# A change to a kernel

A Trainium2 kernel in Tile. Each change is traced through the code before it is run; then its result is given, and at the end why.

## The inputs

From the reference program:

~~~python
D_MODEL = 1024
BATCH = 1
SEQ = 512
DEPTH = 2
CTX_LEN = 256
GRID_W = 64
D_MIX = D_MODEL
W_ATTN = D_MIX // 4
W_FOURIER = D_MIX // 4
W_CONV = D_MIX // 4
W_POOL = D_MIX // 4
HEAD_DIM = 64
N_Q_HEADS = W_ATTN // HEAD_DIM
N_KV_HEADS = 2
Q_PER_KV = N_Q_HEADS // N_KV_HEADS
N_FOURIER_HEADS = 4
FOURIER_HEAD_DIM = W_FOURIER // N_FOURIER_HEADS
CONV_WIDTH = 31
POOL_WINDOWS = (2, 4, 8, 16)
POOL_GROUP = W_POOL // len(POOL_WINDOWS)
D_FF = -(-(8 * D_MODEL) // (3 * 256)) * 256
ROPE_THETA = 10000.0
Q_BLOCK = 128
EPS = 1e-6
ATTN_SCALE = HEAD_DIM ** -0.5
OFF_Q = 0
OFF_K = OFF_Q + N_Q_HEADS * HEAD_DIM
OFF_V = OFF_K + N_KV_HEADS * HEAD_DIM
OFF_F = OFF_V + N_KV_HEADS * HEAD_DIM
OFF_C = OFF_F + W_FOURIER
OFF_P = OFF_C + 2 * W_CONV
D_IN = OFF_P + W_POOL
kernel_name = 'hymba_style_fourier_conv_pool_gqa_dit_block'
_drawn_inputs = setup_inputs
def setup_inputs(seed: int = 0) -> dict:
    key = jax.random.key(seed)
    ks = jax.random.split(key, 24)
    f32 = jnp.float32
    L = DEPTH
    D = D_MODEL
    def nrm(k, shape, scale):
        return jax.random.normal(k, shape, f32) * scale
    return {
        'x': nrm(ks[0], (BATCH, SEQ, D), 1.0),
        'c': nrm(ks[1], (BATCH, D), 1.0),
        'ctx': nrm(ks[2], (BATCH, CTX_LEN, D), 1.0),
        'c_ctx': nrm(ks[3], (D,), 1.0),
        'w_mod': nrm(ks[4], (L, D, 6 * D), D ** -0.5),
        'b_mod': nrm(ks[5], (L, 6 * D), 0.02),
        'g_norm1': 1.0 + nrm(ks[6], (L, D), 0.02),
        'g_norm2': 1.0 + nrm(ks[7], (L, D), 0.02),
        'w_in': nrm(ks[8], (L, D, D_IN), D ** -0.5),
        'q_norm_g': 1.0 + nrm(ks[9], (L, HEAD_DIM), 0.02),
        'k_norm_g': 1.0 + nrm(ks[10], (L, HEAD_DIM), 0.02),
        'w_fourier': nrm(ks[11], (L, W_FOURIER, W_FOURIER), W_FOURIER ** -0.5),
        'conv_dw_w': nrm(ks[12], (L, CONV_WIDTH, W_CONV), CONV_WIDTH ** -0.5),
        'conv_dw_b': nrm(ks[13], (L, W_CONV), 0.02),
        'conv_ln_g': 1.0 + nrm(ks[14], (L, W_CONV), 0.02),
        'conv_ln_b': nrm(ks[15], (L, W_CONV), 0.02),
        'w_conv_pw': nrm(ks[16], (L, W_CONV, W_CONV), W_CONV ** -0.5),
        'w_pool': nrm(ks[17], (L, len(POOL_WINDOWS), POOL_GROUP, POOL_GROUP), POOL_GROUP ** -0.5),
        'pool_scale': 1.0 + nrm(ks[18], (L, W_POOL), 0.02),
        'w_out': nrm(ks[19], (L, D_MIX, D), D_MIX ** -0.5),
        'w_ffn_in': nrm(ks[20], (L, D, 2 * D_FF), D ** -0.5),
        'w_ffn_out': nrm(ks[21], (L, D_FF, D), D_FF ** -0.5),
    }
def setup_inputs(seed=0):
    import zlib
    import numpy as np
    out = dict(_drawn_inputs(seed))
    spreads = {}
    factors = {'ctx': 3.567,
     'g_norm1': 4.925,
     'g_norm2': 9.386,
     'q_norm_g': 8.0,
     'k_norm_g': 8.0,
     'conv_dw_b': 45.33,
     'conv_ln_g': 64.0,
     'conv_ln_b': 64.0,
     'pool_scale': 7.619}
    for name, (base, spread) in spreads.items():
        noise = np.random.default_rng([zlib.crc32(name.encode()), seed]).standard_normal(out[name].shape)
        drawn = base * np.exp(spread * noise) if base else spread * noise
        out[name] = __import__('jax').numpy.asarray(drawn.astype(out[name].dtype))
    for name, factor in factors.items():
        out[name] = (out[name] * factor).astype(out[name].dtype)
    return out
~~~

## The kernel

This version passes the check below. Parts that the changes do not touch are left out, as marked.

~~~python
import math
from collections import namedtuple
from contextlib import ExitStack
import numpy as np
import concourse.bass as bass
import concourse.tile as tile
from concourse import mybir
from concourse._compat import with_exitstack
from concourse.masks import make_identity
F32 = mybir.dt.float32
F32R = mybir.dt.float32r
AF = mybir.ActivationFunctionType
ALU = mybir.AluOpType
AX = mybir.AxisListType
PSUM = bass.MemoryType.PSUM
P = 128
NL, NC = 512, 256
T = NL + NC
D = 1024
KD = D // P
DEPTH = 2
HD = 64
NQ, NKV = 4, 2
CONVW = 31
PADC = CONVW // 2
DFF = 2816
NF = DFF // P
WINDOWS = (2, 4, 8, 16)
EPS = 1e-6
OFF_K, OFF_F, OFF_C, OFF_P, D_IN = 256, 512, 768, 1280, 1536
LAT, CTX = slice(0, NL), slice(NL, T)
V_G1, V_G2, V_BM, V_DB, V_LG, V_LB, V_PS, V_TAP, V_QG, V_KG, NV = \
    0, 8, 16, 64, 66, 68, 70, 72, 134, 198, 262
Pace = namedtuple("Pace", "early taps0 step0 taps side fill share side_n")
PACE = (Pace(3, 6, 1, 2, 4, 3.0, 0.7, 10), Pace(3, 6, 1, 2, 2, 3.0, 0.3, 8))
@with_exitstack
def kernel_body(ctx: ExitStack, tc: tile.TileContext, xT, ctxT, vec, cst, dft,
                                w_mod, w_in, w_fourier, w_conv_pw, w_pool, w_out, w_ffn_in,
                                w_ffn_out, outT):
    nc = tc.nc
    dve, act, pool, pe = nc.vector, nc.scalar, nc.gpsimd, nc.tensor
    cp = ctx.enter_context(tc.tile_pool(name="cp", bufs=1))
    up = ctx.enter_context(tc.tile_pool(name="up", bufs=1))
    alp = ctx.enter_context(tc.tile_pool(name="alp", bufs=16))
    acp = ctx.enter_context(tc.tile_pool(name="acp", bufs=16))
    wp = ctx.enter_context(tc.tile_pool(name="wp", bufs=15))
    dp = ctx.enter_context(tc.tile_pool(name="dp", bufs=1, space=bass.MemoryType.DRAM))
    pp = ctx.enter_context(tc.tile_pool(name="pp", bufs=2, space=PSUM))
    sp = ctx.enter_context(tc.tile_pool(name="sp", bufs=2))
    tags = {f"x{k}": (768, 1) for k in range(KD)}
    tags.update(g0=(816, 1), g1=(816, 1), c0=(784, 1), c1=(784, 1), a0=(768, 1), a1=(784, 1), u0=(768, 1), u1=(768, 1),
                b0=(792, 1), b1=(792, 1), pr=(784, 3), t=(792, 4), qt=(512, 3))
    def U(name, tag, dt=F32):
        w, n = tags[tag]
        return up.tile([P, w], dt, tag=tag, name=name, bufs=n)
    def AL(name, dt=F32R):
        return alp.tile([P, NL], dt, tag="al", name=name)
    def W(name, dt=F32R):
        return wp.tile([P, 1024], dt, tag="w", name=name)
    def RAW(name):
        return W(name, F32)
    flip = [0]
    def PT(name):
        return pp.tile([P, 512], F32, tag="pt", name=name)
    def PF(name):
        return pp.tile([P, 512], F32, tag="pf", name=name)
    def PA(name):
        flip[0] ^= 1
        return (PT, PF)[flip[0]](name)
    def PB(name):
        return pp.tile([P, 1024], F32, tag="pb", name=name)
    def S(name):
        return sp.tile([P, 256 if name == "me" else 32], F32, tag=name, name=name, bufs={"st": 4}.get(name))
    def b32(ap):
        return ap.bitcast(F32)
    def sub_lo(eng, out, full, hi):
        eng.tensor_tensor(out=out, in0=full, in1=b32(hi), op=ALU.subtract)
    vt = cp.tile([P, DEPTH * NV + 16], F32, name="vt")
    act.dma_start(out=vt, in_=vec)
    cs = cp.tile([P, cst.shape[1]], F32, name="cs")
    ident = cp.tile([P, P], F32, name="ident")
    make_identity(nc, ident)
    sel = cp.tile([P, 2], F32, name="sel")
# ... lines 84 to 86 left out
    ones = cp.tile([P, P], F32, name="ones")
    pool.memset(ones, 1.0)
    epst = cp.tile([P, 1], F32, name="epst")
# ... lines 90 to 95 left out
    invw = cs[:, 800:802]
    def vcol(l, off, n=1):
        return vt[:, l * NV + off:l * NV + off + n]
    act.dma_start(out=cs, in_=cst)
    x = [None] * KD
    xsp = dp.tile([KD, P, NL], F32, name="xsp")
    def load_x(k, lat, ctx_=None):
        x[k] = U(f"x{k}", f"x{k}")
        nc.sync.dma_start(out=x[k][:, LAT], in_=lat[k])
        if ctx_ is not None:
            nc.sync.dma_start(out=x[k][:, CTX], in_=ctx_[k])
    scp = cp.tile([P, KD, 32], F32, name="scp")
# ... lines 108 to 110 left out
    modT = [cp.tile([P, 48, 2], F32, name=f"mod{l}") for l in range(DEPTH)]
    aT = [cp.tile([P, 2, KD, 2], F32, name=f"a{l}") for l in range(DEPTH)]
    rtab = [cp.tile([P, 4, HD], F32, name=f"rt{i}") for i in range(4)]
    gsw = [cp.tile([P, 4, HD], F32, name="gs")] * DEPTH
    def behind(i, j):
        tc.add_manual_dep(i.ins, j.ins.name, mybir.DependencyInfo(
            mybir.DependencyClass.NoSync, mybir.DependencyReason.DATA), reason="order")
    gate = [None]
    last_pe = [None]
    def mm(*a, **kw):
        i = last_pe[0] = pe.matmul(*a, **kw)
        if gate[0] is not None:
            behind(i, gate[0])
            gate[0] = None
    def tr(*a):
        i = last_pe[0] = pe.transpose(*a)
        if gate[0] is not None:
            behind(i, gate[0])
            gate[0] = None
    def chain(*gs):
        for g in gs:
            yield from g
    queue, ready = [], {}
    lo_eng = [dve]
    def split(raw, n, name):
        hi, lo = W(name + "h"), W(name + "l")
        act.copy(out=hi[:, :n], in_=raw[:, :n])
        sub_lo(lo_eng[0], lo[:, :n], raw[:, :n], hi[:, :n])
        return hi, lo
    def load(src, name, n=1024):
        raw = RAW(name)
        nc.sync.dma_start(out=raw[:, :n].rearrange("p (a b) -> p a b", b=src.shape[2]), in_=src)
        return split(raw, n, name)
    def rows(ap):
        return ap.rearrange("(k p) c -> p k c", p=P)
    def load_small(l):
        raw = RAW("sm")
        nc.sync.dma_start(out=raw[:, 0:512].rearrange("p (a b) -> p a b", a=2), in_=rows(w_conv_pw[l]))
        pool.memset(raw[:, 512:768], 0.0)
        for g in range(4):
            b, h = g // 2, g % 2
            nc.sync.dma_start(out=raw[64 * h:64 * h + 64, 512 + 128 * b + 64 * h:512 + 128 * b + 64 * h + 64],
                              in_=w_pool[l, g])
        return split(raw, 768, "sm")
    def load_fold(l):
        raw = W("wf", F32)
        nc.sync.dma_start(out=raw[:, 0:512].rearrange("p (a b) -> p a b", a=2), in_=rows(w_fourier[l]))
        hi, lo = W("fwh"), W("fwl")
        for i, bd in enumerate((cosbd, sinbd)):
            ps = PF("fold")
            for b in range(2):
                mm(ps[:, 256 * b:256 * b + 256], bd, raw[:, 256 * b:256 * b + 256], start=True, stop=True)
            act.copy(out=hi[:, 512 * i:512 * i + 512], in_=ps)
            sub_lo(dve, lo[:, 512 * i:512 * i + 512], ps, hi[:, 512 * i:512 * i + 512])
        return hi, lo
    def load_dft(l):
        raw = RAW("dft")
        nc.sync.dma_start(out=raw, in_=dft)
        return split(raw, 1024, "dft")
    for l in range(DEPTH):
        wi = w_in[l]
        for nm, c0, c1 in (("c", OFF_C, OFF_P), ("qkv", 0, OFF_F)):
            for kp in range(4):
                queue.append(((nm, l, kp), lambda wi=wi, kp=kp, c0=c0, c1=c1: load(rows(wi[256 * kp:256 * kp + 256, c0:c1]), "wi")))
        for b in range(2):
            queue.append((("p", l, b), lambda wi=wi, b=b: load(rows(wi[:, OFF_P + 128 * b:OFF_P + 128 * b + 128]), "wi")))
        for h in range(2):
            queue.append((("u", l, h), lambda wi=wi, h=h: load(rows(wi[512 * h:512 * h + 512, OFF_F:OFF_C]), "wi")))
        queue.append((("sm", l), lambda l=l: load_small(l)))
        queue.append((("dft", l), lambda l=l: load_dft(l)))
        queue.append((("fold", l), lambda l=l: load_fold(l)))
        for m in range(KD):
            queue.append((("o", l, m), lambda l=l, m=m: load(rows(w_out[l][:, 128 * m:128 * m + 128]), "wo")))
        def fa(c, l=l):
            queue.append((("fa", l, c), lambda: load(rows(w_ffn_in[l][:, 128 * c:128 * c + 128]), "fa")))
            queue.append((("fg", l, c), lambda: load(rows(w_ffn_in[l][:, DFF + 128 * c:DFF + 128 * c + 128]), "fg")))
        def fo(c, l=l):
            queue.append((("fo", l, c), lambda: load(rows(w_ffn_out[l][128 * c:128 * c + 128, :]), "fo")))
        for s in range(NF // 2):
            fa(2 * s)
# ... lines 191 to 199 left out
    def fetch(key, more=0):
        if not order:
            order.update({k: i for i, (k, _) in enumerate(queue)})
        while issued[0] < min(order[key] + 1 + more, len(queue)):
            k, f = queue[issued[0]]
            issued[0] += 1
            ready[k] = f()
    def need(key):
        fetch(key, ahead[0])
        return ready.pop(key)
    def mm3(out, wh, wl, xh, xl, first, last):
        mm(out, wh, xh, start=first, stop=False)
        mm(out, wh, xl, start=False, stop=False)
        mm(out, wl, xh, start=False, stop=last)
    def scaled_gain(l, i, k0, k1):
        sc = modT[l][:, 8 + 24 * i + k0:8 + 24 * i + k1, :]
        g = vcol(l, (V_G1, V_G2)[i] + k0, k1 - k0).unsqueeze(2).to_broadcast([P, k1 - k0, 2])
        dve.scalar_tensor_tensor(out=aT[l][:, i, k0:k1, :], in0=sc, scalar=1.0, in1=g, op0=ALU.add, op1=ALU.mult)
    def mod_pairs(l, q0, q1, mix=True):
        def fetch_w(q):
            raws = []
            for k in range(0, KD if q < q1 else 0, 4 if mix else 3):
                raw = W("wm", F32) if mix else U("wm", "pr")
                n = min(KD - k, 4 if mix else 3)
                nc.sync.dma_start(out=raw[:, 0:256 * n].rearrange("p (k c) -> p k c", k=n),
                                  in_=rows(w_mod[l, P * k:P * k + P * n, 256 * q:256 * q + 256]))
                raws += [raw[:, 256 * i:256 * i + 256] for i in range(n)]
            return raws
        def finish(q, me):
            ps = PF("mods")
            for c in range(2):
                tr(ps[:, 128 * c:128 * c + 128], me[:, 128 * c:128 * c + 128], ident)
            m2 = modT[l][:, 2 * q:2 * q + 2, :]
            dve.tensor_reduce(out=m2, in_=ps[:, 0:256].rearrange("p (c g w) -> p c w g", c=2, g=4)[:, :, 0:2, :], axis=AX.X, op=ALU.add)
            dve.tensor_tensor(out=m2, in0=m2, in1=vcol(l, V_BM + 2 * q, 2).unsqueeze(2).to_broadcast([P, 2, 2]), op=ALU.add)
            if q // 4 in (1, 4):
                scaled_gain(l, q // 12, 2 * q % 8, 2 * q % 8 + 2)
# ... lines 237 to 277 left out
        ps = PF("mods")
# ... lines 279 to 286 left out
    class Norm:
        def __init__(self, nm, direct=KD - 2):
            self.direct = direct
            if direct:
                self.acc = [U(f"acc{nm}{i}", f"a{i}") for i in range(2)]
            self.seen = set()
            self.R = {}
            self.ps = {}
            self.late = []
            self.applied = set()
# ... lines 297 to 319 left out
        def rstd(self, sl):
# ... lines 321 to 329 left out
            R = U("R", "pr")
# ... lines 331 to 333 left out
        def apply(self, l, i, k, sl, s, A):
# ... lines 335 to 338 left out
            R = self.R[sl.start]
# ... lines 340 to 347 left out
    class Acts:
        def __init__(self, nm, ctx_=True):
            self.lt = [[AL(f"{nm}{i}{k}") for k in range(KD)] for i in "hl"]
            self.ct = [[acp.tile([P, NC], F32R, tag="ac", name=f"{nm}c{i}{k}") for k in range(KD)] for i in "hl"] if ctx_ else None
        def at(self, i, k, sl):
            if sl.start >= NL:
                return self.ct[i][k][:, sl.start - NL:sl.stop - NL]
            return self.lt[i][k][:, sl]
        def h(self, k, sl):
            return self.at(0, k, sl)
        def l(self, k, sl):
            return self.at(1, k, sl)
    def rope_tables(l):
        for i, (off, f) in enumerate(((V_QG, 1.0), (V_KG, HD ** -0.5))):
# ... lines 362 to 369 left out
            pool.tensor_tensor(out=rtab[2 * i + 1], in0=ropes, in1=gs[:, 2 * i + 1:2 * i + 2, :].to_broadcast([P, 4, HD]), op=ALU.mult)
    def head_norm(t, ng, w):
        sq = U("hsq", "t")
        act.activation(out=sq[:, :w], in_=t[:, :w], func=AF.Square)
        r = S("hs")
        dve.tensor_reduce(out=r[:, 0:ng], in_=sq[:, :w].rearrange("p (g d) -> p g d", d=HD), axis=AX.X, op=ALU.add)
        r2 = S("hs2")
        act.activation(out=r2[:, 0:ng], in_=r[:, 0:ng], func=AF.Sqrt, scale=1.0 / HD, bias=epst)
        r3 = S("hs3")
        dve.reciprocal(out=r3[:, 0:ng], in_=r2[:, 0:ng])
        v = t[:, :w].rearrange("p (g d) -> p g d", d=HD)
        dve.tensor_tensor(out=v, in0=v, in1=r3[:, 0:ng].unsqueeze(2).to_broadcast([P, ng, HD]), op=ALU.mult)
    def rope(t, na, nh, a0, i):
        w = na * nh * HD
        t2 = U("rp", "t")
        T1 = rtab[2 * i][:, a0:a0 + na, :].unsqueeze(2).to_broadcast([P, na, nh, HD])
        v = t[:, 0:w].rearrange("p (a h d) -> p a h d", a=na, h=nh)
        vp = t[:, 0:w].rearrange("p (a h f t) -> p a h f t", a=na, h=nh, t=2)
        op = t2[:, 0:w].rearrange("p (a h f t) -> p a h f t", a=na, h=nh, t=2)
        T2 = rtab[2 * i + 1][:, a0:a0 + na, :].rearrange("p a (f t) -> p a f t", t=2)
        for e in range(2):
            dve.tensor_tensor(out=op[:, :, :, :, e], in0=vp[:, :, :, :, 1 - e],
                              in1=T2[:, :, :, e].unsqueeze(2).to_broadcast([P, na, nh, HD // 2]), op=ALU.mult)
        dve.tensor_tensor(out=v, in0=v, in1=T1, op=ALU.mult)
        dve.tensor_tensor(out=t[:, 0:w], in0=t[:, 0:w], in1=t2[:, 0:w], op=ALU.add)
    def ctx_gain(t, c0, n, i, l):
        v = t[:, c0:c0 + n * HD].rearrange("p (g d) -> p g d", d=HD)
        dve.tensor_tensor(out=v, in0=v, in1=gsw[l][:, 2 * i:2 * i + 1, :].to_broadcast([P, n, HD]), op=ALU.mult)
    def mix_phase(l, norm, A, filler):
        pace = PACE[l]
        last = l == DEPTH - 1
        NCH = 4 if last else 6
        streams = [LAT] if last else [LAT, CTX]
        lo_eng[0] = pool
        A = A or Acts("xn")
# ... lines 405 to 435 left out
        cacc = [U(f"ca{b}", f"c{b}") for b in range(2)]
        def tap(b, j):
            return vcol(l, V_TAP + CONVW * b + j)
# ... lines 439 to 451 left out
        def side_taps():
            for j in range(pace.side_n):
                if j == 0:
                    act.activation(out=cacc[1][:, :cwid], in_=glu[1][:, 0:cwid], func=AF.Identity, scale=tap(1, 0), bias=vcol(l, V_DB + 1))
                else:
                    m = U("prod", "a1")
                    act.activation(out=m[:, :cwid], in_=glu[1][:, j:j + cwid], func=AF.Copy, scale=tap(1, j))
                    pool.tensor_tensor(out=cacc[1][:, :cwid], in0=cacc[1][:, :cwid], in1=m[:, :cwid], op=ALU.add)
                yield
        tdone = [False]
        taps, side = conv_taps(), side_taps()
        def pull(n):
            for _ in range(n):
                next(taps, None)
        ksb = U("ksb", "a0")
        qsb = [U(f"q{j}", f"x{6 + j}") for j in range(2)]
        vsb = U("vsb", "x4")
        def qpos(i):
            return (i // 2, (i % 2) * 256) if i < 4 else (i - 4, 512)
        wqs = [need(("qkv", l, kp)) for kp in range(4)]
        for i in (4, 5, 0, 1, 2, 3):
            sl, s = (LAT, 0) if i < 4 else (CTX, 1)
            c0 = 256 if last and s else 0
            ps = PA("qkv")
            t = slice(P * i, P * i + P)
            for k in range(KD):
                norm.apply(l, 0, k, sl, s, A)
                wh, wl = wqs[k // 2]
                c = slice((k % 2) * 512 + c0, (k % 2) * 512 + 512)
                mm(ps[:, c0:512], A.h(k, t), wh[:, c], start=k == 0, stop=False)
                mm(ps[:, c0:512], A.h(k, t), wl[:, c], start=False, stop=False)
                mm(ps[:, c0:512], A.l(k, t), wh[:, c], start=False, stop=k == KD - 1)
            act.copy(out=ksb[:, 128 * i:128 * i + 128], in_=ps[:, 256:384])
            act.copy(out=vsb[:, 128 * i:128 * i + 128], in_=ps[:, 384:512])
            if i < NCH:
                j, o = qpos(i)
                act.copy(out=qsb[j][:, o:o + 256], in_=ps[:, 0:256])
            pull(pace.early)
        def token_major(nm, chunks, sink, PS=PA):
            ws = [need((nm, l, 0)), need((nm, l, 1))]
            for i in chunks:
                ps = PS(nm)
                t = slice(P * i, P * i + P)
                for k in range(KD):
                    wh, wl = ws[k // 4]
                    c = slice((k % 4) * 256, (k % 4) * 256 + 256)
                    mm(ps[:, 0:256], A.h(k, t), wh[:, c], start=k == 0, stop=False)
                    mm(ps[:, 0:256], A.h(k, t), wl[:, c], start=False, stop=False)
                    mm(ps[:, 0:256], A.l(k, t), wh[:, c], start=False, stop=k == KD - 1)
                sink(i, ps)
                yield 2.6
        head_norm(ksb, 12, 768)
        rope(ksb, 4, 2, 0, 1)
        ctx_gain(ksb, 512, 4, 1, l)
        qw = 512 if last else 768
        for j in range(2):
            head_norm(qsb[j], qw // HD, qw)
            if not last:
                ctx_gain(qsb[j], 512, 4, 0, l)
            rope(qsb[j], 2, 4, 2 * j, 0)
        K1 = [U(f"K1{h}", f"x{h}", F32R) for h in range(NKV)]
        K2 = [U(f"K2{h}", f"x{2 + h}", F32R) for h in range(NKV)]
        stk = []
        for j in range(2):
            sh, slo = U(f"ksh{j}", "t", F32R), U(f"ksl{j}", "t", F32R)
            src = ksb[:, 384 * j:384 * j + 384].rearrange("p (g d) -> p g d", d=HD).unsqueeze(2).to_broadcast([P, 6, 2, HD])
            act.copy(out=sh[:, 0:768].rearrange("p (g s d) -> p g s d", g=6, s=2), in_=src)
            dve.tensor_tensor(out=slo[:, 0:768].rearrange("p (g s d) -> p g s d", g=6, s=2), in0=src,
                              in1=b32(sh[:, 0:768]).rearrange("p (g s d) -> p g s d", g=6, s=2), op=ALU.subtract)
            stk.append((sh, slo))
        for h in range(NKV):
            for w, dst in ((0, K1[h]), (1, K2[h])):
                ps = PB("kT")
                for i in range(6):
                    o = ((i % 3) * 2 + h) * 128
                    tr(ps[:, P * i:P * i + P], b32(stk[i // 3][w][:, o:o + 128]), ident)
                act.copy(out=dst[:, 0:768], in_=ps[:, 0:768])
        usb = [U(f"us{j}", f"u{j}") for j in range(2)]
        def u_at(i):
            j, o = (i // 2, 256 * (i % 2)) if i < 4 else (i - 4, 512)
            return usb[j][:, o:o + 256]
        ubs = [U(f"ub{b}", f"b{b}") for b in range(2)]
        M = Acts("mx", ctx_=not last)
        zw = 528 if last else 792
        yw = 512 if last else 776
        ys = {}
        def pool_prep(b):
            ub = ubs[b]
            cur, half = ub, 1
            sums = {}
            for st in range(2 * b + 2):
                nxt = U("ps", "t")
                lo = 64 if st == 2 * b + 1 else 0
                w = zw - 2 * half + 1
                pool.tensor_tensor(out=nxt[lo:, 0:w], in0=cur[lo:, 0:w], in1=cur[lo:, half:half + w], op=ALU.add)
                half *= 2
                sums[half] = nxt
                cur = nxt
            y = U("py", "t")
            for h in range(2):
                win = WINDOWS[2 * b + h]
                sm = sums[win]
                pr = slice(64 * h, 64 * h + 64)
                o = 8 - win // 2
                for base, n in ((o, 512), (o + 520, 256))[:1 if last else 2]:
                    e = sm[pr, base:base + n].rearrange("p (s j) -> p s j", j=8)
                    e = e[:, 0:n // 8:n // 8 - 1, :]
                    pool.tensor_tensor(out=e, in0=e, in1=edge[pr, b], op=ALU.mult)
                dve.scalar_tensor_tensor(out=y[pr, 0:yw], in0=sm[pr, o:o + yw], scalar=invw[pr, b:b + 1],
                                         in1=ub[pr, 8:8 + yw], op0=ALU.mult, op1=ALU.subtract)
            yh, yl = U("pyh", "t", F32R), U("pyl", "t", F32R)
            act.copy(out=yh[:, :yw], in_=y[:, :yw])
            sub_lo(dve, yl[:, :yw], y[:, :yw], yh[:, :yw])
            ys[b] = yh, yl
        def pool_cols():
            for b in range(2):
                wh, wl = need(("p", l, b))
                ub = ubs[b]
                for p0 in ((0, 520) if last else (0, 520, 784)):
                    pool.memset(ub[:, p0:p0 + 8], 0.0)
                for sl, o in zip(streams, (8, 528)):
                    ps = PF("pp")
                    n = sl.stop - sl.start
                    for k in range(KD):
                        if k == 4:
                            yield 0.005 * n
                        mm3(ps[:, :n], wh[:, P * k:P * k + P], wl[:, P * k:P * k + P], A.h(k, sl), A.l(k, sl), k == 0, k == KD - 1)
                    act.copy(out=ub[:, o:o + n], in_=ps[:, :n])
                    if sl is streams[-1]:
                        pool_prep(b)
                    yield 0.005 * n
        smw = []
        def pool_mix():
            smh, sml = need(("sm", l))
            smw[:] = [smh, sml]
            for b in range(2):
                yh, yl = ys[b]
                c = slice(512 + 128 * b, 640 + 128 * b)
                for sl, o in zip(streams, (0, 520)):
                    n = sl.stop - sl.start
                    ps = PF("pm")
                    mm3(ps[:, :n], smh[:, c], sml[:, c], yh[:, o:o + n], yl[:, o:o + n], True, True)
                    sc = vcol(l, V_PS + b)
                    act.activation(out=M.h(6 + b, sl), in_=ps[:, :n], func=AF.Identity, scale=sc)
                    dve.scalar_tensor_tensor(out=M.l(6 + b, sl), in0=ps[:, :n], scalar=sc, in1=b32(M.h(6 + b, sl)),
                                             op0=ALU.mult, op1=ALU.subtract)
                    yield 0.0013 * n
        fs = []
        def hl(t, nm):
            h, lo = AL(nm + "h"), AL(nm + "l")
            act.copy(out=h[:, 0:512], in_=t[:, 0:512])
            sub_lo(dve, lo[:, 0:512], t[:, 0:512], h[:, 0:512])
            return h, lo
        def fourier_prep():
            B, B2 = AL("fb", F32), AL("fd", F32)
            pool.tensor_tensor(out=B2, in0=usb[0][:, 0:512], in1=usb[1][:, 0:512], op=ALU.subtract)
            e = usb[0][:, 0:512]
            pool.tensor_tensor(out=e, in0=e, in1=usb[1][:, 0:512], op=ALU.add)
            pool.tensor_tensor(out=B[:, 0:256], in0=e[:, 0:256], in1=e[:, 256:512], op=ALU.add)
            pool.tensor_tensor(out=B[:, 256:512], in0=e[:, 0:256], in1=e[:, 256:512], op=ALU.subtract)
            fs.extend(hl(B2, "fd"))
            fs[0:0] = hl(B, "fb")
            if not last:
                C = AL("fc", F32)
                pool.tensor_tensor(out=C[:, 0:256], in0=u_at(4), in1=u_at(5), op=ALU.add)
                pool.tensor_tensor(out=C[:, 256:512], in0=u_at(4), in1=u_at(5), op=ALU.subtract)
                fs.extend(hl(C, "fc"))
            return
            yield
        def fourier():
# ... lines 622 to 624 left out
            bh, bl, dh, dl = fs[0:4]
            def mmf(out, h, lo, c, t, first, fin):
                cc, tt = slice(c, c + 128), slice(256 * t, 256 * t + 256)
                mm(out, h[:, cc], th[:, tt], start=first, stop=False)
                mm(out, h[:, cc], tl[:, tt], start=False, stop=False)
                mm(out, lo[:, cc], th[:, tt], start=False, stop=fin)
            G = []
# ... lines 632 to 647 left out
            for o in range(2):
                pp, pq = PF("fp"), PF("fq")
                for ps, w, g0 in ((pp, 0, 0), (pq, 512, 384)):
                    for b in range(2):
                        c = slice(w + 256 * b + 128 * o, w + 256 * b + 128 * o + 128)
                        mm3(ps[:, 0:384], fh[:, c], fl[:, c], G[b][0][:, g0:g0 + 384], G[b][1][:, g0:g0 + 384], b == 0, b == 1)
                q, t = AL("fqs", F32), AL("ft", F32)
                act.copy(out=q[:, 0:384], in_=pq[:, 0:384])
                tv = t[:, 0:512].rearrange("p (n k) -> p k n", k=4)
                two = lambda a: a[:, 0:256].rearrange("p (k n) -> p k n", k=2)
                dve.tensor_tensor(out=tv[:, 0:4:2, :], in0=two(pp), in1=two(q), op=ALU.add)
                dve.tensor_tensor(out=tv[:, 1, :], in0=pp[:, 256:384], in1=q[:, 256:384], op=ALU.add)
                dve.tensor_tensor(out=tv[:, 3, ::-1], in0=pp[:, 256:384], in1=q[:, 256:384], op=ALU.subtract)
                act.copy(out=M.h(2 + o, LAT), in_=t[:, 0:512])
                sub_lo(dve, M.l(2 + o, LAT), t[:, 0:512], M.h(2 + o, LAT))
                yield 1.3
            if last:
                return
            ch, cl = fs[4:6]
            G = []
            for b in range(2):
                p0 = PF("gc")
                mmf(p0[:, 0:256], ch, cl, 128 * b, 0, True, True)
                mmf(p0[:, 256:512], ch, cl, 256 + 128 * b, 1, True, True)
                gh, gl = (U(f"g{b}{i}", "ub"[b] + str(i), F32R)[:, 0:512] for i in range(2))
                v0 = p0.rearrange("p (k c n) -> p k c n", k=2, c=2)
                gv = lambda g: g[:, 0:512].rearrange("p (c k n) -> p k c n", c=2, k=2)
                act.copy(out=gv(gh), in_=v0)
                dve.tensor_tensor(out=gv(gl), in0=v0, in1=gv(b32(gh[:, 0:512])), op=ALU.subtract)
                G.append((gh, gl))
                yield 1.3
            for o in range(2):
                ps = PF("fo")
                for b in range(2):
                    for i in range(2):
                        c = slice(512 * i + 256 * b + 128 * o, 512 * i + 256 * b + 128 * o + 128)
                        g = slice(256 * i, 256 * i + 256)
                        mm3(ps[:, 0:256], fh[:, c], fl[:, c], G[b][0][:, g], G[b][1][:, g], b + i == 0, b + i == 2)
                pv = ps[:, 0:256].rearrange("p (k n) -> p k n", k=2)
                ov = lambda a: a.rearrange("p (n k) -> p k n", k=2)
                act.activation(out=ov(M.h(2 + o, CTX)), in_=pv, func=AF.Copy, scale=math.sqrt(2.0))
                dve.scalar_tensor_tensor(out=ov(M.l(2 + o, CTX)), in0=pv, scalar=math.sqrt(2.0),
                                         in1=ov(b32(M.h(2 + o, CTX))), op0=ALU.mult, op1=ALU.subtract)
                yield 1.3
        at = [U(f"at{j}", ("a0", "x5")[j]) for j in range(2)]
        qTs = {}
        def make_qT(i):
            j, o = qpos(i)
            st = U("qst", "qt", F32R)
            src = qsb[j][:, o:o + 256].rearrange("p (h d) -> p h d", h=4)
            sv = lambda a: a[:, 0:512].rearrange("p (h s d) -> p h s d", h=4, s=2)
            act.copy(out=sv(st)[:, :, 0, :], in_=src)
            dve.tensor_tensor(out=sv(st)[:, :, 1, :], in0=src, in1=sv(b32(st[:, 0:512]))[:, :, 0, :], op=ALU.subtract)
            ps = PT("qT")
            for h in range(NQ):
                tr(ps[:, P * h:P * h + P], b32(st[:, P * h:P * h + P]), ident)
            qTs[i] = U("qT", "qt", F32R)
            act.copy(out=qTs[i][:, 0:512], in_=ps)
        class Tile:
            def __init__(self, q, h):
                self.q, self.h, self.kv = q, h, h // 2
                self.nk = 2 if q >= 4 else 6
                self.k0 = 6 - self.nk
            def soft(self):
                if self.q not in qTs:
                    make_qT(self.q)
                ps = PB("S")
                lhs = qTs[self.q][:, P * self.h:P * self.h + P]
                kw, k0 = P * self.nk, P * self.k0
                for c0 in range(0, kw, 512):
                    c1 = min(kw, c0 + 512)
                    mm(ps[:, c0:c1], lhs, K1[self.kv][:, k0 + c0:k0 + c1], start=True, stop=False)
                    mm(ps[:, c0:c1], lhs, K2[self.kv][:, k0 + c0:k0 + c1], start=False, stop=True)
                st = S("st")
                dve.tensor_reduce(out=st[:, 0:1], in_=ps[:, 0:kw], axis=AX.X, op=ALU.max, negate=True)
                pr = self.pr = U("pr", "pr")
                act.activation(out=pr[:, 0:kw], in_=ps[:, 0:kw], func=AF.Exp, bias=st[:, 0:1], accum_out=st[:, 1:2])
                dve.reciprocal(out=st[:, 2:3], in_=st[:, 1:2])
                act.activation(out=pr[:, 0:kw], in_=pr[:, 0:kw], func=AF.Copy, scale=st[:, 2:3])
            def flip(self, pt_):
                e = self.h % 2
                for j, (c0, n) in enumerate(((0, 2),) if self.nk == 2 else ((0, 4), (4, 2))):
                    pt = PT("PT")
                    for c in range(n):
                        tr(pt[:, P * c:P * c + P], self.pr[:, P * (c0 + c):P * (c0 + c) + P], ident)
                    dst = pt_[j][:, 512 * e:512 * e + P * n]
                    if j:
                        dve.tensor_copy(out=dst, in_=pt[:, 0:P * n])
                    else:
                        act.copy(out=dst, in_=pt[:, 0:P * n])
                if not e:
                    return
                po = PT("pv")
                for c in range(self.nk):
                    v = vsb[:, P * (self.k0 + c) + 64 * self.kv:P * (self.k0 + c) + 64 * self.kv + 64]
                    for g in range(2):
                        o = 512 * g + P * (c % 4)
                        mm(po[64 * g:64 * g + 64, 0:P], v, pt_[c // 4][:, o:o + P], start=c == 0, stop=c == self.nk - 1,
                           tile_position=(0, 64 * g))
                act.copy(out=at[self.kv][:, P * self.q:P * self.q + P], in_=po[:, 0:P])
        def mix_at():
            for kv in range(2):
                for sl in streams:
                    act.copy(out=M.h(kv, sl), in_=at[kv][:, sl])
                    sub_lo(dve, M.l(kv, sl), at[kv][:, sl], M.h(kv, sl))
        def conv_out():
            zt = [U(f"zt{j}", f"g{j}") for j in range(2)]
            mv = S("mv")
            for i in range(NCH):
                t0 = P * i if i < 4 else 527 + P * (i - 4)
                ps = PF("lnT")
                for b in range(2):
                    tr(ps[:, P * b:P * b + P], cacc[b][:, t0:t0 + P], ident)
                st = S("bn")
                dve.bn_stats(out=st[:, 0:6], in_=ps[:, 0:256])
                dve.bn_aggr(out=mv[:, 2 * i:2 * i + 2], in_=st[:, 0:6])
                act.copy(out=zt[i // 3][:, (i % 3) * 256:(i % 3) * 256 + 256], in_=ps[:, 0:256])
                yield 0.22
            mvv = mv[:, 0:2 * NCH].rearrange("p (i s) -> p i s", s=2)
            act.activation(out=mv[:, 16:16 + NCH], in_=mvv[:, :, 1], func=AF.Sqrt, bias=epst)
            dve.reciprocal(out=mv[:, 24:24 + NCH], in_=mv[:, 16:16 + NCH])
            for i in range(NCH):
                z = zt[i // 3][:, (i % 3) * 256:(i % 3) * 256 + 256]
                dve.tensor_scalar(out=z, in0=z, scalar1=mv[:, 2 * i:2 * i + 1], scalar2=mv[:, 24 + i:25 + i],
                                  op0=ALU.subtract, op1=ALU.mult)
            cw_ = P * NCH
            sh, slo = [], []
            for b in range(2):
                s, h, lo = U("cs", "t"), U("csh", ("c0", "t")[b], F32R), U("csl", ("c1", "t")[b], F32R)
                for i0, i1 in ((0, 4), (4, NCH)):
                    if i0 == i1:
                        continue
                    ps = PF("lnB")
                    for i in range(i0, i1):
                        tr(ps[:, P * (i - i0):P * (i - i0) + P], zt[i // 3][:, (i % 3) * 256 + P * b:(i % 3) * 256 + P * b + P], ident)
                    act.activation(out=s[:, P * i0:P * i1], in_=ps[:, 0:P * (i1 - i0)], func=AF.Silu,
                                   scale=vcol(l, V_LG + b), bias=vcol(l, V_LB + b))
                    yield 0.11 * (i1 - i0)
                act.copy(out=h[:, :cw_], in_=s[:, :cw_])
                sub_lo(dve, lo[:, :cw_], s[:, :cw_], h[:, :cw_])
                sh.append(h)
                slo.append(lo)
            for o in range(2):
                for sl in streams:
                    n = sl.stop - sl.start
                    ps = PF("pw")
                    for b in range(2):
                        c = slice(256 * b + 128 * o, 256 * b + 128 * o + 128)
                        mm3(ps[:, :n], smw[0][:, c], smw[1][:, c], sh[b][:, sl], slo[b][:, sl], b == 0, b == 1)
                    act.copy(out=M.h(4 + o, sl), in_=ps[:, :n])
                    sub_lo(dve, M.l(4 + o, sl), ps[:, :n], M.h(4 + o, sl))
                    yield 0.0026 * n
        def tail():
            gs = [fourier(), conv_out()]
            while gs:
                g = gs[-1] if tdone[0] or len(gs) == 1 and ending[0] else gs[0]
                if len(gs) == 1 and not tdone[0]:
                    yield None
                    continue
                c = next(g, "end")
                if c == "end":
                    gs.remove(g)
                else:
                    yield c
        ending = [False]
        tiles = [Tile(q, h) for q in range(NCH) for h in range(NQ)]
        other = chain(pool_cols(), token_major("u", range(NCH), lambda i, ps: act.copy(out=u_at(i), in_=ps[:, 0:256]), PF),
                      fourier_prep(), pool_mix(), tail())
        owed = [0.0]
        def fill(n):
            owed[0] += n
            gate[0] = last_pe[0]
            while owed[0] > 0:
                c = next(other, None)
                if c is None:
                    owed[0] = 0
                    break
                owed[0] -= c
            gate[0] = None
        pull(pace.taps0)
        pt_ = None
        for i in range(len(tiles) + 2):
            if i < len(tiles):
                tiles[i].soft()
            next(filler, None)
            fill(pace.fill * pace.share)
            if i >= 2:
                t = tiles[i - 2]
                if t.h % 2 == 0:
                    pt_ = [W("pt", F32) for _ in range(1 if t.nk == 2 else 2)]
                t.flip(pt_)
            fill(pace.fill * (1 - pace.share))
            if i >= pace.step0:
                pull(pace.taps)
                for _ in range(pace.side):
                    next(side, None)
        pull(99)
        gate[0] = None
        mix_at()
        for _ in other:
            pass
        ahead[0] = 0
        n2 = Norm("b")
        HA, HB = slice(0, 256), slice(256, 512)
        order = (6, 7, 2, 3, 0, 1, 4, 5)
        def part(m, w, sl, ps, ks=order):
            for k in ks:
                mm3(ps, w[0][:, P * k:P * k + P], w[1][:, P * k:P * k + P], M.h(k, sl), M.l(k, sl), k == order[0], k == order[-1])
        def add(m, sl, s, ps):
            dve.scalar_tensor_tensor(out=x[m][:, sl], in0=ps, scalar=modT[l][:, 16 + m, s:s + 1], in1=x[m][:, sl],
                                     op0=ALU.mult, op1=ALU.add)
            n2.square(m, sl)
        def proj(m, w, sl, s, ps):
            ps = ps[:, 0:sl.stop - sl.start]
            part(m, w, sl, ps)
            add(m, sl, s, ps)
        first, second = ((HA, 0), (HB, 0)) if last else ((LAT, 0), (CTX, 1))
        held = {}
# ... lines 866 to 890 left out
        A = Acts("xf", not last)
# ... lines 892 to 899 left out
    def ffn(l, norm, first, second, A, filler):
        last = l == DEPTH - 1
# ... lines 902 to 904 left out
        def glu(c, pa_, pg, sl):
            hh, hlo = h[c]
            n = sl.stop - sl.start
            t = U("ht", "t")
            act.activation(out=t[:, 0:n], in_=pa_, func=AF.Silu)
            dve.tensor_tensor(out=t[:, 0:n], in0=t[:, 0:n], in1=pg, op=ALU.mult)
            act.copy(out=hh[:, sl], in_=t[:, 0:n])
            sub_lo(dve, hlo[:, sl], t[:, 0:n], hh[:, sl])
        def newh(c):
            tg = ("g", "c", "u", "b")[c % 4]
            h[c] = (U("hh", tg + "0", F32R), U("hl", tg + "1", F32R))
# ... lines 916 to 944 left out
        def ag(c, sl, ws):
# ... lines 946 to 954 left out
            glu(c, ps[:, 0:n], ps[:, n:2 * n], sl)
        def out_step(s, sl, st, ws, fin):
            n = sl.stop - sl.start
            for m in range(KD):
# ... lines 959 to 970 left out
        streams = [(LAT, 0)] if last else [(LAT, 0), (CTX, 1)]
# ... lines 972 to 1018 left out
    A = Acts("xn")
# ... lines 1020 to 1027 left out
def _constants():
# ... lines 1029 to 1036 left out
    sin = np.repeat(np.sin(ang), 2, axis=1).astype(f32) * np.tile(np.array([-1, 1], f32), HD // 2)
# ... lines 1038 to 1042 left out
        sl = slice(64 * i, 64 * i + 64)
# ... lines 1044 to 1068 left out
        taps = i["conv_dw_w"][l].T.reshape(2, P, CONVW).transpose(1, 0, 2).reshape(P, 2 * CONVW)
# ... lines 1070 to 1075 left out
_WEIGHTS = ['w_mod', 'w_in', 'w_fourier', 'w_conv_pw', 'w_pool', 'w_out', 'w_ffn_in', 'w_ffn_out']
def kernel(**inputs):
# ... lines 1078 to 1090 left out
    for name, a in ins.items():
        arrays[f"in_{name}_dram"] = a
        args.append(nc.dram_tensor(f"in_{name}_dram", a.shape, mybir.dt.from_np(a.dtype), kind="ExternalInput").ap())
    args.append(nc.dram_tensor("out_0_dram", (KD, P, NL), F32, kind="ExternalOutput").ap())
# ... lines 1095 to 1100 left out
~~~

## The check

Each version is built for the chip and then run in the instruction-level simulator with its race detector on. The run must end, and the outputs must be finite and agree with the reference within bounds. A version can fail by a data race, a semaphore race, a deadlock, NaN or inf, wrong values, a read of memory that it has not written, or a refusal by the build. The simulator fills memory that was never written with NaN and refuses most reads of bytes that still belong to an earlier tile. Tile gives a tile its slot at its first write; tiles of one tag take their slots in the order in which the code first writes them, while other ready work may be reordered; a deadlock over slots is found when the kernel is built. The race detector takes semaphore waits and drains, with what follows from them, as order. Queue order serves between TensorE's matmuls and transposes, except in the row-tile case below; on another engine it does not order a compute instruction's write after an earlier compute instruction's read, whatever the distance. It also counts as data races, when nothing orders them, two engines on one PSUM bank and 32-partition quadrant, reads included; two matmuls from different row tiles of one tiling mode into one bank and quadrant; and two Pool instructions in which different Q7 cores both read or both write the same 16 partitions, the cores being counted from each operand's start partition. A wait on an engine's compute instruction covers its earlier compute instructions. Most reads of SBUF or PSUM bytes last written under another tensor's name are refused, padding included.

## Change 1, to the kernel above

~~~diff
--- before.py
+++ after.py
@@ -31,8 +31,8 @@
 LAT, CTX = slice(0, NL), slice(NL, T)
 V_G1, V_G2, V_BM, V_DB, V_LG, V_LB, V_PS, V_TAP, V_QG, V_KG, NV = \
     0, 8, 16, 64, 66, 68, 70, 72, 134, 198, 262
-Pace = namedtuple("Pace", "early taps0 step0 taps side fill share side_n")
-PACE = (Pace(3, 6, 1, 2, 4, 3.0, 0.7, 10), Pace(3, 6, 1, 2, 2, 3.0, 0.3, 8))
+Pace = namedtuple("Pace", "early pre taps0 step0 taps side fill share side_n")
+PACE = (Pace(2, 20.0, 4, 0, 2, 4, 3.0, 0.7, 10), Pace(2, 12.0, 4, 0, 2, 2, 3.0, 0.3, 8))
 @with_exitstack
 def kernel_body(ctx: ExitStack, tc: tile.TileContext, xT, ctxT, vec, cst, dft,
                                 w_mod, w_in, w_fourier, w_conv_pw, w_pool, w_out, w_ffn_in,
@@ -500,32 +500,6 @@
                     mm(ps[:, 0:256], A.l(k, t), wh[:, c], start=False, stop=k == KD - 1)
                 sink(i, ps)
                 yield 2.6
-        head_norm(ksb, 12, 768)
-        rope(ksb, 4, 2, 0, 1)
-        ctx_gain(ksb, 512, 4, 1, l)
-        qw = 512 if last else 768
-        for j in range(2):
-            head_norm(qsb[j], qw // HD, qw)
-            if not last:
-                ctx_gain(qsb[j], 512, 4, 0, l)
-            rope(qsb[j], 2, 4, 2 * j, 0)
-        K1 = [U(f"K1{h}", f"x{h}", F32R) for h in range(NKV)]
-        K2 = [U(f"K2{h}", f"x{2 + h}", F32R) for h in range(NKV)]
-        stk = []
-        for j in range(2):
-            sh, slo = U(f"ksh{j}", "t", F32R), U(f"ksl{j}", "t", F32R)
-            src = ksb[:, 384 * j:384 * j + 384].rearrange("p (g d) -> p g d", d=HD).unsqueeze(2).to_broadcast([P, 6, 2, HD])
-            act.copy(out=sh[:, 0:768].rearrange("p (g s d) -> p g s d", g=6, s=2), in_=src)
-            dve.tensor_tensor(out=slo[:, 0:768].rearrange("p (g s d) -> p g s d", g=6, s=2), in0=src,
-                              in1=b32(sh[:, 0:768]).rearrange("p (g s d) -> p g s d", g=6, s=2), op=ALU.subtract)
-            stk.append((sh, slo))
-        for h in range(NKV):
-            for w, dst in ((0, K1[h]), (1, K2[h])):
-                ps = PB("kT")
-                for i in range(6):
-                    o = ((i % 3) * 2 + h) * 128
-                    tr(ps[:, P * i:P * i + P], b32(stk[i // 3][w][:, o:o + 128]), ident)
-                act.copy(out=dst[:, 0:768], in_=ps[:, 0:768])
         usb = [U(f"us{j}", f"u{j}") for j in range(2)]
         def u_at(i):
             j, o = (i // 2, 256 * (i % 2)) if i < 4 else (i - 4, 512)
@@ -689,6 +663,106 @@
                 dve.scalar_tensor_tensor(out=ov(M.l(2 + o, CTX)), in0=pv, scalar=math.sqrt(2.0),
                                          in1=ov(b32(M.h(2 + o, CTX))), op0=ALU.mult, op1=ALU.subtract)
                 yield 1.3
+        def conv_out():
+            zt = [U(f"zt{j}", f"g{j}") for j in range(2)]
+            mv = S("mv")
+            for i in range(NCH):
+                t0 = P * i if i < 4 else 527 + P * (i - 4)
+                ps = PF("lnT")
+                for b in range(2):
+                    tr(ps[:, P * b:P * b + P], cacc[b][:, t0:t0 + P], ident)
+                st = S("bn")
+                dve.bn_stats(out=st[:, 0:6], in_=ps[:, 0:256])
+                dve.bn_aggr(out=mv[:, 2 * i:2 * i + 2], in_=st[:, 0:6])
+                act.copy(out=zt[i // 3][:, (i % 3) * 256:(i % 3) * 256 + 256], in_=ps[:, 0:256])
+                yield 0.22
+            mvv = mv[:, 0:2 * NCH].rearrange("p (i s) -> p i s", s=2)
+            act.activation(out=mv[:, 16:16 + NCH], in_=mvv[:, :, 1], func=AF.Sqrt, bias=epst)
+            dve.reciprocal(out=mv[:, 24:24 + NCH], in_=mv[:, 16:16 + NCH])
+            for i in range(NCH):
+                z = zt[i // 3][:, (i % 3) * 256:(i % 3) * 256 + 256]
+                dve.tensor_scalar(out=z, in0=z, scalar1=mv[:, 2 * i:2 * i + 1], scalar2=mv[:, 24 + i:25 + i],
+                                  op0=ALU.subtract, op1=ALU.mult)
+            cw_ = P * NCH
+            sh, slo = [], []
+            for b in range(2):
+                s, h, lo = U("cs", "t"), U("csh", ("c0", "t")[b], F32R), U("csl", ("c1", "t")[b], F32R)
+                for i0, i1 in ((0, 4), (4, NCH)):
+                    if i0 == i1:
+                        continue
+                    ps = PF("lnB")
+                    for i in range(i0, i1):
+                        tr(ps[:, P * (i - i0):P * (i - i0) + P], zt[i // 3][:, (i % 3) * 256 + P * b:(i % 3) * 256 + P * b + P], ident)
+                    act.activation(out=s[:, P * i0:P * i1], in_=ps[:, 0:P * (i1 - i0)], func=AF.Silu,
+                                   scale=vcol(l, V_LG + b), bias=vcol(l, V_LB + b))
+                    yield 0.11 * (i1 - i0)
+                act.copy(out=h[:, :cw_], in_=s[:, :cw_])
+                sub_lo(dve, lo[:, :cw_], s[:, :cw_], h[:, :cw_])
+                sh.append(h)
+                slo.append(lo)
+            for o in range(2):
+                for sl in streams:
+                    n = sl.stop - sl.start
+                    ps = PF("pw")
+                    for b in range(2):
+                        c = slice(256 * b + 128 * o, 256 * b + 128 * o + 128)
+                        mm3(ps[:, :n], smw[0][:, c], smw[1][:, c], sh[b][:, sl], slo[b][:, sl], b == 0, b == 1)
+                    act.copy(out=M.h(4 + o, sl), in_=ps[:, :n])
+                    sub_lo(dve, M.l(4 + o, sl), ps[:, :n], M.h(4 + o, sl))
+                    yield 0.0026 * n
+        def tail():
+            gs = [fourier(), conv_out()]
+            while gs:
+                g = gs[-1] if tdone[0] or len(gs) == 1 and ending[0] else gs[0]
+                if len(gs) == 1 and not tdone[0]:
+                    yield None
+                    continue
+                c = next(g, "end")
+                if c == "end":
+                    gs.remove(g)
+                else:
+                    yield c
+        ending = [False]
+        other = chain(pool_cols(), token_major("u", range(NCH), lambda i, ps: act.copy(out=u_at(i), in_=ps[:, 0:256]), PF),
+                      fourier_prep(), pool_mix(), tail())
+        owed = [0.0]
+        def fill(n):
+            owed[0] += n
+            gate[0] = last_pe[0]
+            while owed[0] > 0:
+                c = next(other, None)
+                if c is None:
+                    owed[0] = 0
+                    break
+                owed[0] -= c
+            gate[0] = None
+        fill(pace.pre)
+        head_norm(ksb, 12, 768)
+        rope(ksb, 4, 2, 0, 1)
+        ctx_gain(ksb, 512, 4, 1, l)
+        qw = 512 if last else 768
+        for j in range(2):
+            head_norm(qsb[j], qw // HD, qw)
+            if not last:
+                ctx_gain(qsb[j], 512, 4, 0, l)
+            rope(qsb[j], 2, 4, 2 * j, 0)
+        K1 = [U(f"K1{h}", f"x{h}", F32R) for h in range(NKV)]
+        K2 = [U(f"K2{h}", f"x{2 + h}", F32R) for h in range(NKV)]
+        stk = []
+        for j in range(2):
+            sh, slo = U(f"ksh{j}", "t", F32R), U(f"ksl{j}", "t", F32R)
+            src = ksb[:, 384 * j:384 * j + 384].rearrange("p (g d) -> p g d", d=HD).unsqueeze(2).to_broadcast([P, 6, 2, HD])
+            act.copy(out=sh[:, 0:768].rearrange("p (g s d) -> p g s d", g=6, s=2), in_=src)
+            dve.tensor_tensor(out=slo[:, 0:768].rearrange("p (g s d) -> p g s d", g=6, s=2), in0=src,
+                              in1=b32(sh[:, 0:768]).rearrange("p (g s d) -> p g s d", g=6, s=2), op=ALU.subtract)
+            stk.append((sh, slo))
+        for h in range(NKV):
+            for w, dst in ((0, K1[h]), (1, K2[h])):
+                ps = PB("kT")
+                for i in range(6):
+                    o = ((i % 3) * 2 + h) * 128
+                    tr(ps[:, P * i:P * i + P], b32(stk[i // 3][w][:, o:o + 128]), ident)
+                act.copy(out=dst[:, 0:768], in_=ps[:, 0:768])
         at = [U(f"at{j}", ("a0", "x5")[j]) for j in range(2)]
         qTs = {}
         def make_qT(i):
@@ -750,80 +824,7 @@
                 for sl in streams:
                     act.copy(out=M.h(kv, sl), in_=at[kv][:, sl])
                     sub_lo(dve, M.l(kv, sl), at[kv][:, sl], M.h(kv, sl))
-        def conv_out():
-            zt = [U(f"zt{j}", f"g{j}") for j in range(2)]
-            mv = S("mv")
-            for i in range(NCH):
-                t0 = P * i if i < 4 else 527 + P * (i - 4)
-                ps = PF("lnT")
-                for b in range(2):
-                    tr(ps[:, P * b:P * b + P], cacc[b][:, t0:t0 + P], ident)
-                st = S("bn")
-                dve.bn_stats(out=st[:, 0:6], in_=ps[:, 0:256])
-                dve.bn_aggr(out=mv[:, 2 * i:2 * i + 2], in_=st[:, 0:6])
-                act.copy(out=zt[i // 3][:, (i % 3) * 256:(i % 3) * 256 + 256], in_=ps[:, 0:256])
-                yield 0.22
-            mvv = mv[:, 0:2 * NCH].rearrange("p (i s) -> p i s", s=2)
-            act.activation(out=mv[:, 16:16 + NCH], in_=mvv[:, :, 1], func=AF.Sqrt, bias=epst)
-            dve.reciprocal(out=mv[:, 24:24 + NCH], in_=mv[:, 16:16 + NCH])
-            for i in range(NCH):
-                z = zt[i // 3][:, (i % 3) * 256:(i % 3) * 256 + 256]
-                dve.tensor_scalar(out=z, in0=z, scalar1=mv[:, 2 * i:2 * i + 1], scalar2=mv[:, 24 + i:25 + i],
-                                  op0=ALU.subtract, op1=ALU.mult)
-            cw_ = P * NCH
-            sh, slo = [], []
-            for b in range(2):
-                s, h, lo = U("cs", "t"), U("csh", ("c0", "t")[b], F32R), U("csl", ("c1", "t")[b], F32R)
-                for i0, i1 in ((0, 4), (4, NCH)):
-                    if i0 == i1:
-                        continue
-                    ps = PF("lnB")
-                    for i in range(i0, i1):
-                        tr(ps[:, P * (i - i0):P * (i - i0) + P], zt[i // 3][:, (i % 3) * 256 + P * b:(i % 3) * 256 + P * b + P], ident)
-                    act.activation(out=s[:, P * i0:P * i1], in_=ps[:, 0:P * (i1 - i0)], func=AF.Silu,
-                                   scale=vcol(l, V_LG + b), bias=vcol(l, V_LB + b))
-                    yield 0.11 * (i1 - i0)
-                act.copy(out=h[:, :cw_], in_=s[:, :cw_])
-                sub_lo(dve, lo[:, :cw_], s[:, :cw_], h[:, :cw_])
-                sh.append(h)
-                slo.append(lo)
-            for o in range(2):
-                for sl in streams:
-                    n = sl.stop - sl.start
-                    ps = PF("pw")
-                    for b in range(2):
-                        c = slice(256 * b + 128 * o, 256 * b + 128 * o + 128)
-                        mm3(ps[:, :n], smw[0][:, c], smw[1][:, c], sh[b][:, sl], slo[b][:, sl], b == 0, b == 1)
-                    act.copy(out=M.h(4 + o, sl), in_=ps[:, :n])
-                    sub_lo(dve, M.l(4 + o, sl), ps[:, :n], M.h(4 + o, sl))
-                    yield 0.0026 * n
-        def tail():
-            gs = [fourier(), conv_out()]
-            while gs:
-                g = gs[-1] if tdone[0] or len(gs) == 1 and ending[0] else gs[0]
-                if len(gs) == 1 and not tdone[0]:
-                    yield None
-                    continue
-                c = next(g, "end")
-                if c == "end":
-                    gs.remove(g)
-                else:
-                    yield c
-        ending = [False]
         tiles = [Tile(q, h) for q in range(NCH) for h in range(NQ)]
-        other = chain(pool_cols(), token_major("u", range(NCH), lambda i, ps: act.copy(out=u_at(i), in_=ps[:, 0:256]), PF),
-                      fourier_prep(), pool_mix(), tail())
-        owed = [0.0]
-        def fill(n):
-            owed[0] += n
-            gate[0] = last_pe[0]
-            while owed[0] > 0:
-                c = next(other, None)
-                if c is None:
-                    owed[0] = 0
-                    break
-                owed[0] -= c
-            gate[0] = None
         pull(pace.taps0)
         pt_ = None
         for i in range(len(tiles) + 2):
~~~

### Trace

1. Hunks in order.
 - `Pace`: adds `pre` (20.0 for layer 0, 12.0 for layer 1); `early` 3→2, `taps0` 6→4, `step0` 1→0.
 - The block from `head_norm(ksb, ...)` to the `K1`/`K2` copies leaves its place after `token_major`. It uses tags `t`, `hs`, `hs2`, `hs3`, `x0`..`x3` and `pb`.
 - `conv_out`, `tail`, `other`, `owed` and `fill` now stand before it, followed by `fill(pace.pre)`, then the moved block. Tags of the filler include `w`, `pf`, `t`, `u0`/`u1`, `b0`/`b1`.
 - The old copies of `conv_out`, `tail`, `other` and `fill` are removed.

2. Names. Are the closures defined before use? `pool_cols`, `pool_mix`, `fourier` and `M` stand above the new `fill`; `tdone`, `cacc` and `A` are earlier still. `K1`, `K2` and `at` are read only from `soft` and `flip`, called in the loop. Python finds every name.

3. How far does `fill(20.0)` run in layer 0? `pool_cols` yields `0.005 * n` twice per stream: 2.56 + 2.56 + 1.28 + 1.28 = 7.68 per `b`, so 15.36 for both. That leaves 4.64. Resuming runs past the last yield into `token_major`, at 2.6 per chunk: chunk 0 leaves 2.04, chunk 1 leaves -0.56. Hence both `pool_prep` calls are traced, with u chunks 0 and 1. `pool_mix` is not reached. In layer 1, 12.0 - 10.24 = 1.76, so one chunk runs.

4. Tag `t` has four slots: `t=(792, 4)`. Its code order in layer 0 around here is now `pool_prep(0)`: ps, ps, py, pyh, pyl; `pool_prep(1)`: ps ×4, py, pyh, pyl; then `hsq`, `rp`, `hsq`, ..., `ksh0`, `ksl0`, `ksh1`, `ksl1`. Before the change the norm and key tiles came first.

5. Who frees pyh and pyl? `ys[b] = yh, yl` is read only in `pool_mix`, by `mm3(ps[:, :n], smh[:, c], sml[:, c], yh[...], yl[...])`. For `b=1`: yh0 and yl0 hold two slots; ps1..ps4 alternate in the other two, ending with ps3 (`sums[8]`) and ps4 (`sums[16]`), both still needed by the y computation. The new `py` is a fifth live tile. It must wait for `pool_mix` with b=0.

6. Does that count contradict the passing version? There `py` for b=1 also waits, but every `hsq` and `ksh` tile has had its slot already. `soft` and `flip` use tags `pb`, `pr`, `qt`, `st`, `pt` and `w`, and `a0` and `x5` for `at`, none of them `t`, so attention goes on, later ready filler reaches `pool_mix`, and yh0/yl0 are released. The wait resolves by reordering.

7. Can it resolve the same way now? `hsq` of the moved block stands behind py1, pyh1 and pyl1 in tag `t`, so `head_norm(ksb, ...)` cannot start. Even if py1 had found a slot, yh0, yl0, yh1 and yl1 would fill all four until `pool_mix`. So `rope`, `ksh`/`ksl` and `K1`/`K2` wait for `pool_mix`.

8. Can `pool_mix` run before K1? Its PSUM comes from `PF("pm")`, whose first write follows those of the u chunks in tag `pf`. Loop budget with `owed` = -0.56:
 - i=0: +2.1 gives 1.54, chunk 2, -1.06; +0.9 gives -0.16.
 - i=1: +2.1 gives 1.94, chunk 3, -0.66; +0.9 gives 0.24, chunk 4, -2.36.
 - i=2: +2.1 gives -0.26; then `t.flip(pt_)` for tile 0; +0.9 gives 0.64, chunk 5.

9. Are those chunks tied to attention? `fill` sets `gate[0] = last_pe[0]`, and the next `mm` calls `behind(i, gate[0])`. For chunk 2, the first of the loop, the generator `filler` stands between `soft` and `fill`, and its body is partly unseen, so that gate is left aside. For chunk 5 nothing stands between `flip` and `fill`. Tile 0 has h=0, so `flip` returns at `if not e`, and the last PE instruction is a `tr` of `self.pr`. That tile comes from the softmax of a matmul on `K1`. So the first write of chunk 5's `pf` tile follows K1.

10. The circle: K1 ← ksh ← `hsq` slot in `t` ← py1 slot ← release of yh0/yl0 by `pool_mix` ← `pf` order after u chunk 5 ← gate on `flip(0)` ← `soft(0)` ← K1. Every edge is in printed lines.

11. Remaining places. `K1`/`K2` keep their tags `x0`..`x3`; `ksb` and `qsb` are untouched by the pre-fill, so the later reads see the same values. The tap counts change only pacing; `pull(99)` still finishes. `conv_taps` is partly left out and is not needed here.

12. Forecast: the slots of tag `t` should close into a cycle in layer 0, before any value could be wrong. No schedule respecting tag order and the gate avoids it, so the build should report a deadlock.

Verdict before the run: it deadlocks (chance of passing: 4 in 100).

### Result

The version deadlocked.

~~~text
DeadlockException: Deadlock detected!
Tile x4_2770 (needed by I-2771, InstDMACopy from kernel.py::104) is waiting for a slot of tag 'x4' (without tag= or offset=, a tile's tag is its name) of pool 'up' (bufs=1); all of that tag's slots are held by vsb_707.
Tile x6_2776 (needed by I-2777, InstDMACopy from kernel.py::104) is waiting for a slot of tag 'x6' (without tag= or offset=, a tile's tag is its name) of pool 'up' (bufs=1); all of that tag's slots are held by q0_705.
Tile x7_2779 (needed by I-2780, InstDMACopy from kernel.py::104) is waiting for a slot of tag 'x7' (without tag= or offset=, a tile's tag is its name) of pool 'up' (bufs=1); all of that tag's slots are held by q1_706.
Tile py_1105 (needed by I-1108, InstTensorScalarPtr from kernel.py::534) is waiting for a slot of tag 't' of pool 'up' (bufs=4); all of that tag's slots are held by ps_1101, ps_1103, pyh_1032, pyl_1033.
If the tiles on a line above must be live at the same time, raise bufs= for their tag or give some of them another tag.
  line 1096, in kernel: with tile.TileContext(nc, schedule_with_timeline_sim=True) as tc:
~~~

## Trying a fix

Steps 5 and 10 found it: `py_1105` is py1, held out of tag `t` by `ps_1101`, `ps_1103` (step 5's ps3, ps4) and `pyh_1032`, `pyl_1033` (yh0, yl0). The `x4`, `x6`, `x7` lines only follow. `pre` must reach past `pool_mix` in both layers.

~~~diff
--- before.py
+++ after.py
@@ -33,5 +33,5 @@
     0, 8, 16, 64, 66, 68, 70, 72, 134, 198, 262
 Pace = namedtuple("Pace", "early pre taps0 step0 taps side fill share side_n")
-PACE = (Pace(2, 20.0, 4, 0, 2, 4, 3.0, 0.7, 10), Pace(2, 12.0, 4, 0, 2, 2, 3.0, 0.3, 8))
+PACE = (Pace(2, 32.8, 4, 0, 2, 4, 3.0, 0.7, 10), Pace(2, 21.8, 4, 0, 2, 2, 3.0, 0.3, 8))
 @with_exitstack
 def kernel_body(ctx: ExitStack, tc: tile.TileContext, xT, ctxT, vec, cst, dft,
~~~

Layer 0 has spent 15.36 + 15.6 + 1.664 = 32.624 before the last `pool_mix` piece, layer 1 10.24 + 10.4 + 0.6656 = 21.3056. Budgets 32.8 and 21.8 trace that piece and stop before `fourier`. So `pool_mix` frees all four `t` tiles without K1, and `hsq` follows. The risk is tag `w`: `fourier` now starts at the first loop step, and its weights, the prefetch depth being unseen, may crowd the `pt` tiles. A pass is likelier than not. Chance of passing: 75 in 100.

The patched version passed the check.

The pass confirms that tracing `pool_mix` before the moved block breaks the circle; tag `w` did not block. It proves neither budget alone and no chip was tried. The patch cures the fault; the remaining u chunks and `pool_mix` are now traced before the moved block and no longer between the attention steps. The sentence that `pre` "must reach past `pool_mix`" is false: by count, `pre` below 6.4 in layer 0 and below 2.56 in layer 1 would also stop before any `pool_prep`, untested.

## Why change 1 failed

The deciding rule is Tile's: tiles of one tag are first written in code order, so a tile that waits for a slot holds back all later tiles of its tag, whatever else may be reordered. Before the change the norm and key tiles of `t` stood ahead of `pool_prep`, so the wait of `py` never stood before K1. The link through the gate stays likely, since the message names only slot waits.

On a chip. The build stops while the instructions are being ordered, so no program exists and nothing reaches a chip.

The trace in hindsight. The forecast was right; steps 5 and 7 decided it. The sums of steps 3 and 8 recount correctly. One sentence of step 2 is false: `at` is written in `flip` and read in `mix_at`, which is called after the loop; the forecast does not rest on it. Step 9 set the unseen `filler` aside and took its edge from printed lines. The pass of the patched version agrees with the circle of step 10 but does not test its gate edge alone. No second fault showed.

To carry over. When filler is moved ahead of a block that shares a pool tag, run its yield costs to see which tiles now come first in that tag, and check whether any of them waits for, or keeps its slot until, a consumer that cannot run before the block.
